# A change to a kernel

A Trainium2 kernel in Tile. Each change is traced through the code before it is run; then its result is given, and at the end why.

## The inputs

From the reference program:

~~~python
D_MODEL = 2048
BATCH = 1
SEQ = 256
DEPTH = 2
DEC_BATCH = 1
DEC_SEQ = 512
PAST_LEN = 128
N_BRANCH = 4
W_BR = D_MODEL // N_BRANCH
D_MIX = N_BRANCH * W_BR
H_GDN = 4
DK_GDN = W_BR // H_GDN
GDN_CONV = 5
GDN_CHUNK = 64
H_DIFF = 4
DV_DIFF = W_BR // H_DIFF
DQK_DIFF = DV_DIFF // 2
ROT_DIM = DQK_DIFF // 4
ROPE_THETA = 500000.0
Q_BLOCK = 128
CONV_W = 3
H_MEM = 4
D_MEM_HEAD = W_BR // H_MEM
N_MEM = 256
EPS = 1e-6
IN_SPLITS = (3 * W_BR, 2 * H_GDN, 2 * H_GDN, W_BR,
             W_BR, W_BR, W_BR, W_BR,
             W_BR, W_BR, W_BR, W_BR,
             W_BR, W_BR)
IN_COLS = sum(IN_SPLITS)
IN_SPLIT_IDX = tuple(int(i) for i in np.cumsum(IN_SPLITS)[:-1])
kernel_name = 'hybrid_gdn_diffattn_shortconv_memory_encoder'
_drawn_inputs = setup_inputs
def setup_inputs(seed: int = 0) -> dict:
    key = jax.random.key(seed)
    ks = jax.random.split(key, 20)
    nrm = jax.random.normal
    dt = jnp.exp(jax.random.uniform(ks[10], (DEPTH, 2, H_GDN), minval=math.log(1e-3), maxval=math.log(1e-1)))
    return {
        'x_prompt': nrm(ks[0], (BATCH, SEQ, D_MODEL), jnp.float32),
        'x_sample': nrm(ks[1], (DEC_BATCH, DEC_SEQ, D_MODEL), jnp.float32),
        'mem_prompt': nrm(ks[2], (BATCH, N_MEM, D_MODEL), jnp.float32),
        'mem_sample': nrm(ks[3], (DEC_BATCH, N_MEM, D_MODEL), jnp.float32),
        'norm_pre': 1.0 + 0.01 * nrm(ks[4], (DEPTH, D_MODEL), jnp.float32),
        'norm_post': 1.0 + 0.01 * nrm(ks[5], (DEPTH, D_MODEL), jnp.float32),
        'norm_mem': 1.0 + 0.01 * nrm(ks[6], (DEPTH, D_MODEL), jnp.float32),
        'w_in': nrm(ks[7], (DEPTH, D_MODEL, IN_COLS), jnp.float32) * D_MODEL ** -0.5,
        'gdn_conv': nrm(ks[8], (DEPTH, GDN_CONV, 3 * W_BR), jnp.float32) * GDN_CONV ** -0.5,
        'gdn_A_log': jnp.log(jax.random.uniform(ks[9], (DEPTH, 2, H_GDN), minval=1.0, maxval=16.0)),
        'gdn_dt_bias': jnp.log(jnp.expm1(dt)),
        'gdn_norm': 1.0 + 0.01 * nrm(ks[11], (DEPTH, DK_GDN), jnp.float32),
        'diff_lambda': 0.1 * nrm(ks[12], (DEPTH, 4, DQK_DIFF), jnp.float32),
        'diff_norm': 1.0 + 0.01 * nrm(ks[13], (DEPTH, DV_DIFF), jnp.float32),
        'conv_w': nrm(ks[14], (DEPTH, CONV_W, W_BR), jnp.float32) * CONV_W ** -0.5,
        'w_mem_kv': nrm(ks[15], (DEPTH, D_MODEL, 2 * W_BR), jnp.float32) * D_MODEL ** -0.5,
        'w_out': nrm(ks[16], (DEPTH, D_MIX, D_MODEL), jnp.float32) * D_MIX ** -0.5,
    }
def setup_inputs(seed=0):
    import zlib
    import numpy as np
    out = dict(_drawn_inputs(seed))
    spreads = {}
    factors = {'norm_pre': 2.798,
     'norm_post': 4.923,
     'norm_mem': 42.136,
     'gdn_norm': 189.685,
     'diff_norm': 200.0,
     'diff_lambda': 3.959}
    for name, (base, spread) in spreads.items():
        noise = np.random.default_rng([zlib.crc32(name.encode()), seed]).standard_normal(out[name].shape)
        drawn = base * np.exp(spread * noise) if base else spread * noise
        out[name] = __import__('jax').numpy.asarray(drawn.astype(out[name].dtype))
    for name, factor in factors.items():
        out[name] = (out[name] * factor).astype(out[name].dtype)
    return out
~~~

## The kernel

This version passes the check below. Parts that the changes do not touch are left out, as marked.

~~~python
import math
from contextlib import ExitStack
import numpy as np
import concourse.bass as bass
import concourse.tile as tile
from concourse import mybir
F32 = mybir.dt.float32
F32R = mybir.dt.float32r
I32 = mybir.dt.int32
AF = mybir.ActivationFunctionType
ALU = mybir.AluOpType
AX = mybir.AxisListType
PSUM = bass.MemoryType.PSUM
DRAM = bass.MemoryType.DRAM
P = 128
D = 2048
KT = D // P
NS, NP = 512, 256
T = NS + NP
NCH = T // P
DEPTH = 2
NMEM = 256
EPS = 1e-6
GROUPS = ((0, NS, 0, 4), (NS, NP, 4, 2))
COL = dict(aq=0, ak=512, av=1024, az=1552, bq=2064, bk=2576, bv=3088, bz=3600,
           cb=4112, cc=4624, cx=5136, cz=5648, mq=6160, mz=6672)
DECO, BETO = 1536, 1544
PARTS = dict(A=("ak", "aq", "av", "az"), B=("bq", "bk", "bv", "bz"), C=("cc", "cx", "cb", "cz"), M=("mq", "mz"))
def unit_order():
    u = [(p, h) for h in range(3) for g in "ABCM" for p in PARTS[g]]
    return u + [(p, 3) for p in PARTS["A"] + PARTS["B"] + ("cc", "cx", "mq", "mz", "cb", "cz")]
UNITS = unit_order()
UIDX = {u: i for i, u in enumerate(UNITS)}
NU = len(UNITS)
YORD = [0, 4, 8, 12, 1, 5, 9, 13, 2, 6, 10, 14, 3, 7, 15, 11]
NSLOT = 24
TICK = 0.6
class Job:
    def __init__(self, src, segs, out, done=None, ready=None, wscale=None, start=None):
        self.src, self.segs, self.out, self.done, self.ready = src, segs, out, done, ready
        self.wscale, self.start = wscale, start
        self.w = [None] * 4
class Task:
    def __init__(self, gen):
        self.gen, self.need, self.wait = gen, 0, 0
class Trunk:
    def __init__(self, ctx, tc, io):
        self.ctx, self.tc, self.nc, self.io = ctx, tc, tc.nc, io
        self.uid = 0
        self.cst = ctx.enter_context(tc.tile_pool(name="cst", bufs=1))
        self.hp = ctx.enter_context(tc.tile_pool(name="hp", bufs=KT))
        self.wp = ctx.enter_context(tc.tile_pool(name="wp", bufs=3))
        self.sm = ctx.enter_context(tc.tile_pool(name="sm", bufs=2))
        self.pp = ctx.enter_context(tc.tile_pool(name="pp", bufs=2, space=PSUM))
        self.ps = ctx.enter_context(tc.tile_pool(name="ps", bufs=4, space=PSUM))
        self.dr = ctx.enter_context(tc.tile_pool(name="dr", bufs=2, space=DRAM))
        self.tasks = []
        self.jobs = []
    def nm(self, s):
        self.uid += 1
        return f"{s}_{self.uid}"
    def small(self, m, tag, bufs=None):
        return self.sm.tile([P, m], F32, tag=tag, name=self.nm(tag), bufs=bufs)
    def psl(self):
        return self.ps.tile([P, 512], F32, tag="s", name=self.nm("s"))
    def ppt(self):
        return self.pp.tile([P, 1024], F32, tag="pp", name=self.nm("pp"))
    def sc(self, name="t"):
        return self.wk.tile([P, 774], F32, tag="t", name=self.nm(name), bufs=NSLOT)
    def sc3(self, name="t"):
        return self.sc(name)[:, :T].rearrange("p (n c) -> p n c", n=NCH)
    def hslot(self, g):
        return self.hp.tile([P, 2, GROUPS[g][1]], F32R, tag=f"h{g}", name=self.nm(f"h{g}"))
    def spawn(self, gen, front=False):
        t = Task(gen)
        if front:
            self.tasks.insert(0, t)
        else:
            self.tasks.append(t)
    def tick(self):
        room = 4
        for t in list(self.tasks):
            if t.wait > 0:
                t.wait -= 1
                continue
            if t.need > room:
                continue
            room -= t.need
            try:
                r = next(t.gen)
            except StopIteration:
                self.tasks.remove(t)
                continue
            t.need, t.wait = r if isinstance(r, tuple) else (r or 0, 0)
    def until(self, cond):
        n = 0
        while not cond():
            self.tick()
            n += 1
            assert n < 2000, "a task waits for something that never comes"
    def wload(self, i):
        if i < len(self.quarters):
            job, q = self.quarters[i]
            rf = self.wp.tile([P, 4, P], F32, tag="raw", name=self.nm("raw"))
            self.nc.sync.dma_start(rf, job.src[:, 4 * q:4 * q + 4, :])
            job.w[q] = rf
    def wsplit(self, i):
        if i >= len(self.quarters):
            return
        nc = self.nc
        job, q = self.quarters[i]
        rf = job.w[q]
        hi = self.wp.tile([P, 4, P], F32R, tag="hi", name=self.nm("hi"))
        lo = self.wp.tile([P, 4, P], F32R, tag="lo", name=self.nm("lo"))
        if job.wscale is None:
            nc.scalar.copy(hi, rf)
            nc.vector.tensor_tensor(lo, rf, hi.bitcast(F32), ALU.subtract)
        else:
            for j in range(4):
                w = job.wscale[:, 4 * q + j:4 * q + j + 1]
                nc.scalar.activation(hi[:, j, :], rf[:, j, :], AF.Copy, scale=w)
                nc.vector.scalar_tensor_tensor(lo[:, j, :], rf[:, j, :], w, hi[:, j, :].bitcast(F32),
                                               ALU.mult, ALU.subtract)
        job.w[q] = (hi, lo)
    def run_jobs(self):
        nc = self.nc
        self.quarters = [(job, q) for job in self.jobs for q in range(4)]
        for i in range(3):
            self.wload(i)
        for i in range(2):
            self.wsplit(i)
        work = 1.0
        for i, (job, q) in enumerate(self.quarters):
            if q == 0 and job.start is not None:
                job.start()
            if work >= TICK or q == 0:
                self.tick()
                work = 0.0
            work += sum(GROUPS[g][1] for g in job.segs) / T
            self.wload(i + 3)
            self.wsplit(i + 2)
            if job.ready is not None:
                self.until(lambda: job.ready(q))
            if q == 0:
                job.ps = job.out()
            hi, lo = job.w[q]
            for j in range(4):
                k = 4 * q + j
                for w, x in ((hi, 0), (hi, 1), (lo, 0)):
                    for g in job.segs:
                        o, n = GROUPS[g][:2]
                        nc.tensor.matmul(job.ps[:, o:o + n], w[:, j, :], job.H[g][k][:, x, :],
                                         start=(k == 0 and w is hi and x == 0), stop=(k == KT - 1 and w is lo))
            if q == 3 and job.done is not None:
                job.done(job.ps)
        self.until(lambda: not self.tasks)
    def job(self, src, segs, out, H, **kw):
        j = Job(src, segs, out, **kw)
        j.H = H
        self.jobs.append(j)
        return j
    def load_consts(self):
        nc, io, cst = self.nc, self.io, self.cst
        def ld(name, shape, src):
            t = cst.tile(shape, F32, name=name)
            nc.gpsimd.dma_start(t, src)
            return t
        self.nmem = cst.tile([P, DEPTH, KT], F32, name="nmem_s")
        nc.scalar.dma_start(self.nmem, io["nmem"])
        m = ld("masks_s", [P, 6, P], io["masks"])
        self.ident, self.LE, self.GT, self.GE, self.LT, self.ones = (m[:, i, :] for i in range(6))
        self.npre = ld("npre_s", [P, DEPTH, KT], io["npre"])
        self.npost = ld("npost_s", [P, DEPTH, KT], io["npost"])
        self.ropeC = ld("ropeC", [P, NS], io["rope_c"])
        self.ropeS = ld("ropeS", [P, NS], io["rope_s"])
        self.gconv = ld("gconv_s", [P, DEPTH, 12, 5], io["gconv"])
        self.cconv = ld("cconv_s", [P, DEPTH, 4, 3], io["cconv"])
        self.gn = ld("gnorm_s", [P, DEPTH], io["gnorm"])
        self.dn = ld("dnorm_s", [P, DEPTH], io["dnorm"])
        self.dtb = ld("dtb_s", [P, DEPTH, 8], io["dtb"].partition_broadcast(P))
        self.alog = ld("alog_s", [P, DEPTH, 8], io["alog"].partition_broadcast(P))
    def params(self):
        nc, cst = self.nc, self.cst
        lpt, prt = self.sc("lp"), self.sc("lpr")
        lp = lpt[:, 0:512].rearrange("p (l a c) -> p l a c", l=DEPTH, a=4)
        pr = prt[:, 0:256].rearrange("p (l a c) -> p l a c", l=DEPTH, a=2)
        nc.gpsimd.dma_start(lp, self.io["dlam"].partition_broadcast(P))
        self.gnw = cst.tile([P, DEPTH], F32, name="gnw")
        nc.vector.tensor_scalar(self.gnw, self.gn, 0.5, None, ALU.mult)
        self.dnw = cst.tile([P, DEPTH], F32, name="dnw")
        self.nA = cst.tile([P, DEPTH, 8], F32, name="nA")
        nc.scalar.activation(self.nA, self.alog, AF.Exp)
        nc.vector.tensor_scalar(self.nA, self.nA, -1.0, None, ALU.mult)
        self.nlam = cst.tile([P, DEPTH], F32, name="nlam")
        sm = cst.tile([P, DEPTH, 2], F32, name="lamsm")
        for l in range(DEPTH):
            li = 0.8 - 0.6 * math.exp(-0.3 * l)
            nc.vector.tensor_scalar(self.dnw[:, l:l + 1], self.dn[:, l:l + 1], 0.5 * (1.0 - li), None, ALU.mult)
            for j in range(2):
                nc.vector.tensor_tensor(pr[:, l, j, :], lp[:, l, 2 * j, :], lp[:, l, 2 * j + 1, :], ALU.mult)
        nc.vector.tensor_reduce(sm, pr, AX.X, ALU.add)
        nc.scalar.activation(sm, sm, AF.Exp)
        for l in range(DEPTH):
            li = 0.8 - 0.6 * math.exp(-0.3 * l)
            nc.vector.tensor_tensor(self.nlam[:, l:l + 1], sm[:, l, 1:2], sm[:, l, 0:1], ALU.subtract)
            nc.vector.tensor_scalar(self.nlam[:, l:l + 1], self.nlam[:, l:l + 1], -li, None, ALU.add)
    def rsqrt(self, s, m, tag="rs"):
        nc = self.nc
        y = self.small(m, tag + "y")
        t = self.small(m, tag + "t")
        nc.vector.tensor_scalar(y.bitcast(I32), s.bitcast(I32), 1, None, ALU.logical_shift_right)
        nc.vector.tensor_scalar(y.bitcast(I32), y.bitcast(I32), -1, 0x5F3759DF, ALU.mult, ALU.add)
        for _ in range(3):
            nc.vector.tensor_tensor(t, y, y, ALU.mult)
            nc.vector.scalar_tensor_tensor(t, t, -0.5, s, ALU.mult, ALU.mult)
            nc.vector.scalar_tensor_tensor(y, t, 1.5, y, ALU.add, ALU.mult)
        return y
    def rstd_rows(self, acc, off, width, out):
        nc = self.nc
        nch = width // P
        yield 1
        ps = self.psl()
        for n in range(nch):
            nc.tensor.matmul(ps[:, n:n + 1], acc[:, off + n * P:off + (n + 1) * P], self.ones[:, 0:1])
        s = self.small(nch, "nbs")
        nc.vector.tensor_scalar(s, ps[:, :nch], 1.0 / D, EPS, ALU.mult, ALU.add)
        y = self.rsqrt(s, nch, "nb")
        dgt = self.sc("dg")
        dg = dgt[:, :width].rearrange("p (n c) -> p n c", n=nch)
        nc.vector.tensor_tensor(dg, self.ident.unsqueeze(1).to_broadcast([P, nch, P]),
                                y.unsqueeze(2).to_broadcast([P, nch, P]), ALU.mult)
        yield 2
        for o in range(0, width, 512):
            w = min(512, width - o)
            pb = self.psl()
            nc.tensor.matmul(pb[:, :w], self.ones, dgt[:, o:o + w])
            nc.scalar.copy(out[:, off + o:off + o + w], pb[:, :w])
    def split(self, slot, t):
        nc = self.nc
        nc.scalar.copy(slot[:, 0, :], t)
        nc.vector.tensor_tensor(slot[:, 1, :], t, slot[:, 0, :].bitcast(F32), ALU.subtract)
    def memory_jobs(self):
        nc, io = self.nc, self.io
        W = 2 * NMEM
        self.kTd = [self.dr.tile([P, 4, W], F32, tag=f"kTd{l}", name=f"kTd{l}", bufs=1) for l in range(DEPTH)]
        self.vd = [self.dr.tile([P, 4, 512], F32, tag=f"vd{l}", name=f"vd{l}", bufs=1) for l in range(DEPTH)]
        H = [[], None]
        self.mem_rb, self.kv_done = None, 0
        def load():
            acc = self.sc("macc")
            mt = []
            for k in range(KT):
                t = self.sc("mem")[:, :W]
                nc.sync.dma_start(t, io["memT"][k * P:(k + 1) * P, :])
                mt.append(t)
            for q in range(4):
                for k in range(4 * q, 4 * q + 4):
                    s = self.hslot(0)
                    H[0].append(s)
                    if k % 2:
                        nc.vector.tensor_copy(s[:, 0, :], mt[k])
                        nc.gpsimd.tensor_tensor(s[:, 1, :], mt[k], s[:, 0, :].bitcast(F32), ALU.subtract)
                    else:
                        self.split(s, mt[k])
                yield 0
            for k in range(KT):
                if k == 0:
                    nc.scalar.activation(acc[:, :W], mt[k], AF.Square)
                elif k % 2:
                    sq = self.sc("msq")[:, :W]
                    nc.gpsimd.tensor_tensor(sq, mt[k], mt[k], ALU.mult)
                    nc.vector.tensor_tensor(acc[:, :W], acc[:, :W], sq, ALU.add)
                else:
                    sq = self.sc("msq")[:, :W]
                    nc.scalar.activation(sq, mt[k], AF.Square)
                    nc.gpsimd.tensor_tensor(acc[:, :W], acc[:, :W], sq, ALU.add)
                if k % 8 == 7:
                    yield 0
            rb = self.sc("mrb")
            yield from self.rstd_rows(acc, 0, W, rb)
            self.mem_rb = rb
            yield 0
            self.params()
        def evac(l, c):
            def done(ps):
                def go():
# ... lines 287 to 291 left out
                    if c < 4:
                        yield 0
                        nc.sync.dma_start(self.kTd[l][:, c, :], t[:, :W])
                        return
                    yield 1
# ... lines 297 to 301 left out
                    yield 0
                    nc.sync.dma_start(self.vd[l][:, :, (c - 4) * P:(c - 3) * P],
                                      t2[:, :W].rearrange("p (m c) -> p m c", m=4))
                self.spawn(go(), front=True)
            return done
        self.spawn(load())
        for l in range(DEPTH):
            for c in range(8):
                last = l == DEPTH - 1 and c == 7
                self.job(io["wkv"][l, c], (0,), self.ppt, H, done=evac(l, c), wscale=self.nmem[:, l, :],
                         ready=lambda q, i=8 * l + c: len(H[0]) >= 4 * q + 4 and self.kv_done >= i - 1,
                         start=(lambda: self.spawn(self.first_sample())) if last else
                               ((lambda: self.spawn(self.first_x())) if l == 0 and c == 2 else None))
    def first_x(self):
        nc, io = self.nc, self.io
        acc = self.sc("xacc")
        xs = self.xs = []
        self.x_rb = None
        for k in range(KT):
            t = self.sc("x")[:, :T]
            nc.sync.dma_start(t, io["xT"][k * P:(k + 1) * P, :])
            xs.append(t)
            if k % 2:
                yield 0
        for k in range(KT):
            if k == 0:
                nc.scalar.activation(acc[:, :T], xs[k], AF.Square)
            else:
                sq = self.sc("xsq")[:, :T]
                nc.scalar.activation(sq, xs[k], AF.Square)
                nc.gpsimd.tensor_tensor(acc[:, :T], acc[:, :T], sq, ALU.add)
            yield 0
        rb = self.sc("xrb")
        yield from self.rstd_rows(acc, 0, T, rb)
        yield 0
        for k in range(KT):
            nc.vector.scalar_tensor_tensor(xs[k], xs[k], self.npre[:, 0, k:k + 1], rb[:, :T], ALU.mult, ALU.mult)
            s = self.hslot(1)
            self.split(s, xs[k][:, NS:T])
            self.Hl[0][1].append(s)
            yield 0
        self.x_rb = rb
    def first_sample(self):
        for q in range(4):
            yield 0
            while self.x_rb is None:
                yield 0
            for k in range(4 * q, 4 * q + 4):
                s = self.hslot(0)
                self.split(s, self.xs[k][:, 0:NS])
                self.Hl[0][0].append(s)
    def decay_weights(self, l):
        nc = self.nc
        rawt = self.sc("dbraw")
        raw = rawt[:, 0:KT * 16].rearrange("p (k c) -> p k c", k=KT)
        nc.sync.dma_start(raw, self.io["wdb"][l])
        yield 0
        wt = self.wk.tile([P, 774], F32R, tag="t", name=self.nm("dbw"), bufs=NSLOT)
        w = self.dbw = wt[:, 0:KT * 32].rearrange("p (k c) -> p k c", k=KT)
        nc.scalar.copy(w[:, :, 0:16], raw)
        nc.vector.tensor_tensor(w[:, :, 16:32], raw, w[:, :, 0:16].bitcast(F32), ALU.subtract)
    def decay_products(self, l, g, H):
        nc, w = self.nc, self.dbw
        o, n = GROUPS[g][:2]
        ps = self.psl()
        for k in range(KT):
            for x in range(2):
                nc.tensor.matmul(ps[:32, :n], w[:, k, :], H[g][k][:, x, :],
                                 start=(k == 0 and x == 0), stop=(k == KT - 1 and x == 1))
        if self.dT is None:
            self.dT = self.sc("dT")
        nc.scalar.copy(self.dT[:32, o:o + n], ps[:32, :n])
# ... lines 374 to 393 left out
        be = self.small(8 * NCH, "be4", 2).rearrange("p (e n) -> p e n", e=8)
# ... lines 395 to 414 left out
    def gate(self, ps):
        nc = self.nc
        g = self.sc("gate")
        nc.scalar.activation(g[:, :T], ps[:, :T], AF.Tanh, scale=0.5)
        nc.vector.scalar_tensor_tensor(g[:, :T], g[:, :T], 1.0, ps[:, :T], ALU.add, ALU.mult)
        return g
    def head_norm_out(self, o, c, w, st, l, yi):
# ... lines 422 to 427 left out
        yield 0
        if c is not None:
            c2 = self.small(NCH, "c2")
            nc.vector.tensor_tensor(c2, c, c, ALU.mult)
            nc.vector.tensor_tensor(so, so, c2, ALU.mult)
        nc.vector.tensor_scalar(so, so, 1.0 / P, EPS, ALU.mult, ALU.add)
        r = self.rsqrt(so, NCH, "hn")
        if c is not None:
            nc.vector.tensor_tensor(r, r, c, ALU.mult)
        nc.gpsimd.tensor_tensor(o, o, r.unsqueeze(2).to_broadcast([P, NCH, P]), ALU.mult)
        while "g" not in st:
            yield 0
        g = st["g"]
# ... lines 441 to 443 left out
        for off, ln, n0, nn in GROUPS:
# ... lines 445 to 448 left out
        for (off, ln, n0, nn), pt in zip(GROUPS, pts):
            nc.vector.scalar_tensor_tensor(y[:, off:off + ln], pt[:, :ln], w, g[:, off:off + ln], ALU.mult, ALU.mult)
        yield from self.store_y(l, yi, y)
    def store_y(self, l, yi, y):
        yield 0
        self.nc.sync.dma_start(self.yd[yi], y[:, :T])
        self.ydone.add((l, yi))
    def gdn_conv(self, l, ti, ps, dst, st, flag):
# ... lines 457 to 461 left out
        nc.scalar.copy(cb[:, 516:772], ps[:, 512:768])
        acc = self.sc("cva")
        a = acc[:, 0:770]
        w = self.gconv[:, l, ti, :]
        nc.vector.tensor_scalar(a, cb[:, 0:770], w[:, 0:1], None, ALU.mult)
# ... lines 467 to 471 left out
        for (off, ln, n0, nn), s in zip(GROUPS, (0, 514)):
            nc.vector.scalar_tensor_tensor(
                dst[:, n0:n0 + nn, :], cb[:, s:s + ln].rearrange("p (n c) -> p n c", n=nn), 1.0,
                acc[:, s:s + ln].rearrange("p (n c) -> p n c", n=nn), ALU.add, ALU.mult)
        st[flag] = dst
    def A(self, l, h):
        st = {}
        def conv(flag, ti):
            return lambda ps: self.spawn(self.gdn_conv(l, ti, ps, self.sc3("a" + flag), st, flag), front=True)
        def gate(ps):
            def go():
                st["g"] = self.gate(ps)
                yield 0
            self.spawn(go(), front=True)
        return dict(ak=(lambda: self.spawn(self.gdn(l, h, st)), conv("k", 4 + h)), aq=(None, conv("q", h)),
                    av=(None, conv("v", 8 + h)), az=(None, gate))
    def gdn(self, l, h, st):
        nc = self.nc
        while l not in self.dec:
            yield 0
        dec = self.dec[l]
# ... lines 493 to 499 left out
        A = []
        for d in range(2):
# ... lines 502 to 511 left out
            A.append(a)
        while "k" not in st:
            yield 0
        k = st["k"]
# ... lines 516 to 519 left out
        for off, ln, n0, nn in GROUPS:
# ... lines 521 to 535 left out
        U = []
        for d in range(2):
            nc.vector.tensor_tensor(nD[:, d, :], dec["be"][:, 2 * h + d, :], rk2, ALU.mult)
# ... lines 539 to 543 left out
        yield 0
        while "q" not in st:
            yield 0
        q = st["q"]
# ... lines 548 to 563 left out
        for off, ln, n0, nn in GROUPS:
# ... lines 565 to 573 left out
        nc.vector.tensor_scalar(cq, rq, P ** -0.5, None, ALU.mult)
        while "v" not in st:
            yield 0
        v = st["v"]
        yield 2
        nv = self.sc3("nv")
        for off, ln, n0, nn in GROUPS:
# ... lines 581 to 583 left out
            nc.vector.tensor_tensor(nv[:, n0:n0 + nn, :], pt[:, :ln].rearrange("p (n c) -> p n c", n=nn),
                                    nE[:, n0:n0 + nn].unsqueeze(2).to_broadcast([P, nn, P]), ALU.mult)
        while "inv" not in st:
            yield 0
        o = self.sc3("ao")
        yield from self.gdn_scan(h, dec, k, q, ktok, nv, U, A, nD, nDR, o)
        yield from self.head_norm_out(o, cq, self.gnw[:, l:l + 1], st, l, h)
    def gdn_inverse(self, wt, st):
        nc, wk = self.nc, self.wk
# ... lines 593 to 600 left out
        ud = self.dr.tile([2, NCH, P, 32], F32, tag="ud", name=self.nm("ud"))
        nc.sync.dma_start(ud.rearrange("d n p c -> p d n c"), cd)
        yield 0
        ul = wk.tile([48, 32, 32], F32, tag="ul", name=self.nm("ul"), bufs=1)
        nc.sync.dma_start(ul, ud.rearrange("d n (b r) c -> (d n b) r c", b=4))
        tl = self.sc("tl")[:48]
        yield 0
# ... lines 608 to 619 left out
        xd = self.dr.tile([2, NCH, P, 32], F32, tag="xd", name=self.nm("xd"))
        nc.sync.dma_start(xd.rearrange("d n (b r) c -> (d n b) r c", b=4), ul)
        yield 0
        c2t = self.sc("c2")
        c2 = c2t[:, :2 * NCH * 32].rearrange("p (d n c) -> p d n c", d=2, n=NCH)
        nc.sync.dma_start(c2, xd.rearrange("d n p c -> p d n c"))
        yield 0
        ct = self.sc("ct")
# ... lines 628 to 644 left out
        for n in range(NCH):
            for d, R, C in pairs:
                rhs = c2[b32[R], 0, n, :] if d == 0 else ct[b32[R], n, :]
                nc.tensor.matmul(z3[b32[C], n, :], wt[d][b32[R], n, b32[C]], rhs)
        zt = self.sc("z")
# ... lines 650 to 669 left out
        for n in range(NCH):
            for d in range(2):
                R, C = h64[d], h64[1 - d]
# ... lines 673 to 679 left out
        for n in range(NCH):
            for d in range(2):
                R, C = h64[d], h64[1 - d]
                nc.tensor.matmul(w3[R, n, :], z[C, n, :], wt[d][C, n, C])
        for d in range(2):
            R, C = h64[d], h64[1 - d]
            nc.vector.tensor_copy(wt[d][R, :, C], w3[R])
        st["inv"] = True
    def gdn_scan(self, h, dec, k, q, ktok, nv, W, A, nD, nDR, o):
        nc, wk = self.nc, self.wk
        chains = [(0, [0, 1, 2, 3]), (1, [3, 2, 1, 0]), (0, [4, 5]), (1, [5, 4])]
        S = [None] * 4
        seen = set()
        def add_o(n, src, sc=None):
            if n not in seen:
                if sc is None:
                    nc.vector.tensor_copy(o[:, n, :], src)
                else:
                    nc.vector.tensor_scalar(o[:, n, :], src, sc, None, ALU.mult)
                seen.add(n)
            elif sc is None:
                nc.vector.tensor_tensor(o[:, n, :], o[:, n, :], src, ALU.add)
            else:
                nc.vector.scalar_tensor_tensor(o[:, n, :], src, sc, o[:, n, :], ALU.mult, ALU.add)
        def quad(name):
            return self.sc(name)[:, 0:512].rearrange("p (a c) -> p a c", a=4)
        for step in range(4):
            act = [(ci, d, ch[step], step == len(ch) - 1) for ci, (d, ch) in enumerate(chains) if step < len(ch)]
            r = {}
            if step == 0:
                for ci, d, n, _ in act:
                    r[ci] = nv[:, n, :]
            else:
                yield 2
                rt = quad("r")
# ... lines 715 to 730 left out
            for ci, d, n, _ in act:
                nc.tensor.matmul(pb[:, ci * P:(ci + 1) * P], W[d][:, n, :], r[ci])
            for ci, d, n, last in act:
                nc.scalar.activation(xt[:, ci, :], pb[:, ci * P:(ci + 1) * P], AF.Copy, scale=nD[:, d, n:n + 1])
                if not last:
                    nc.vector.tensor_scalar(xrt[:, ci, :], pb[:, ci * P:(ci + 1) * P], nDR[:, d, n:n + 1], None, ALU.mult)
            yield 2
            pc = {}
            for i in range(0, len(act), 2):
                pt = self.psl()
                for j, (ci, d, n, last) in enumerate(act[i:i + 2]):
                    pc[ci] = pt[:, j * 256:(j + 1) * 256]
                    if not last:
                        nc.tensor.matmul(pc[ci][:, P:2 * P], ktok[:, n, :], xrt[:, ci, :])
                    nc.tensor.matmul(pc[ci][:, 0:P], A[d][:, n, :], xt[:, ci, :])
            for ci, d, n, last in act:
                if last:
                    continue
                src = pc[ci][:, P:2 * P]
                if step == 0:
                    S[ci] = wk.tile([P, P], F32, tag=f"S{ci}", name=self.nm("S"), bufs=1)
                    nc.vector.tensor_copy(S[ci], src)
                else:
                    nc.vector.scalar_tensor_tensor(S[ci], S[ci], dec["eT"][:, 2 * h + d, n:n + 1], src,
                                                   ALU.mult, ALU.add)
# ... lines 756 to 762 left out
        for off, ln, _, _ in GROUPS:
            nc.gpsimd.tensor_tensor(t[:, off:off + ln], t[:, off:off + ln], self.ropeC[:, :ln], ALU.mult)
        yield 0
        for off, ln, _, _ in GROUPS:
# ... lines 767 to 772 left out
        st = {}
        def qk(flag, scale):
            def done(ps):
                def go():
                    t = self.sc("b" + flag)
                    nc.scalar.activation(t[:, :T], ps[:, :T], AF.Copy, scale=scale)
                    yield 0
                    yield from self.rope(t[:, :T])
                    st[flag] = t
                self.spawn(go(), front=True)
            return done
        def vdone(ps):
            def go():
                vT = self.sc("vT")
                nc.scalar.copy(vT[:, :T], ps[:, :T])
                yield 2
                v = self.sc3("bv")
                for off, ln, n0, nn in GROUPS:
                    pt = self.psl()
                    for n in range(nn):
                        nc.tensor.transpose(pt[:, n * P:(n + 1) * P], vT[:, (n0 + n) * P:(n0 + n + 1) * P], self.ident)
                    nc.scalar.copy(v[:, n0:n0 + nn, :].rearrange("p n c -> p (n c)"), pt[:, :ln])
                st["v"] = v
            self.spawn(go(), front=True)
        def gate(ps):
            def go():
                st["g"] = self.gate(ps)
                yield 0
            self.spawn(go(), front=True)
        return dict(bq=(lambda: self.spawn(self.diff(l, h, st)), qk("q", 0.125)), bk=(None, qk("k", 1.0)),
                    bv=(None, vdone), bz=(None, gate))
    def diff(self, l, h, st):
        while "k" not in st or "q" not in st:
            yield 0
        o = self.sc3("bo")
        st["n"] = 0
        t = Task(self.diff_group(l, GROUPS[0], st, o))
        self.tasks.append(t)
        yield from self.diff_group(l, GROUPS[1], st, o)
        while st["n"] < 2:
            yield 0
        yield from self.head_norm_out(o, None, self.dnw[:, l:l + 1], st, l, 4 + h)
    def diff_group(self, l, group, st, o):
        nc = self.nc
        q, k = st["q"], st["k"]
        off, ln, n0, nn = group
        for qb in range(nn):
# ... lines 820 to 823 left out
            E = [self.sc("E")[:, :ln] for _ in range(2)]
# ... lines 825 to 840 left out
            PT = self.sc("PT")
            nc.scalar.copy(PT[:, :ln], pt[:, :ln])
            while "v" not in st:
                yield 0
            yield 1
# ... lines 846 to 852 left out
    def M(self, l, h):
        nc = self.nc
        st = {}
        def start():
            kv = [self.sc("mk")[:, :2 * NMEM], self.sc("mv")[:, :512].rearrange("p (m c) -> p m c", m=4)]
            nc.sync.dma_start(kv[0], self.kTd[l][:, h, :])
            nc.sync.dma_start(kv[1], self.vd[l][:, :, h * P:(h + 1) * P])
            st["kv"] = kv
        def qdone(ps):
            def go():
                q = self.sc("mq")
                nc.scalar.copy(q[:, :T], ps[:, :T])
                st["q"] = q
                yield 0
            self.spawn(go(), front=True)
            self.spawn(self.mem(l, h, st))
        def gate(ps):
            def go():
                st["g"] = self.gate(ps)
                yield 0
            self.spawn(go(), front=True)
        return dict(mq=(start, qdone), mz=(None, gate))
    def mem(self, l, h, st):
        nc = self.nc
        scale = P ** -0.5
        while "q" not in st:
            yield 0
        q, (kT, v) = st["q"], st["kv"]
        y = None
        for p in range(3):
            g = 0 if p < 2 else 1
            yield 1
            pt = self.psl()
# ... lines 886 to 907 left out
            PT = self.sc("mPT")
            nc.scalar.copy(PT[:, :512], pq)
            while "g" not in st:
                yield 0
            yield 1
# ... lines 913 to 920 left out
    def C(self, l, i):
        nc = self.nc
        st = {}
        def cc(ps):
            def go():
                st["c"] = self.sc("cc")
                nc.scalar.copy(st["c"][:, :T], ps[:, :T])
                yield 0
            self.spawn(go(), front=True)
        def cx(ps):
            def go():
# ... lines 932 to 936 left out
                yield 0
                acc = st["a"] = self.sc("ca")
                a = acc[:, 0:769]
                w = self.cconv[:, l, i, :]
                nc.vector.tensor_scalar(a, cb[:, 0:769], w[:, 0:1], None, ALU.mult)
                for t in (1, 2):
                    nc.vector.scalar_tensor_tensor(a, cb[:, t:t + 769], w[:, t:t + 1], a, ALU.mult, ALU.add)
            self.spawn(go(), front=True)
        def cbd(ps):
            def go():
                y, acc = self.sc("cy"), st.pop("a")
                nc.vector.scalar_tensor_tensor(y[:, 0:NS], ps[:, 0:NS], 0.5, acc[:, 0:NS], ALU.mult, ALU.mult)
                nc.vector.scalar_tensor_tensor(y[:, NS:T], ps[:, NS:T], 0.5, acc[:, 513:769], ALU.mult, ALU.mult)
                st["y"] = y
                yield 0
            self.spawn(go(), front=True)
        def cz(ps):
            def go():
                g = self.gate(ps)
                y = st.pop("y")
                nc.vector.tensor_tensor(y[:, :T], y[:, :T], g[:, :T], ALU.mult)
                yield from self.store_y(l, 8 + i, y)
            self.spawn(go(), front=True)
        return dict(cc=(None, cc), cx=(None, cx), cb=(None, cbd), cz=(None, cz))
    def layer_jobs(self, l, first):
        io = self.io
        heads = {}
        H = self.Hl[l]
        self.Y[l] = [[], []]
        def part(name, h):
            g = name[0].upper()
            if (g, h) not in heads:
                heads[g, h] = getattr(self, g)(l, h)
            return heads[g, h][name]
        pss = {}
        def grab(i):
            def get():
                if i not in pss:
                    pss[i] = self.ppt()
                return pss[i]
            return get
        for gi, g in enumerate(first):
            for i in range(2):
                n, h = UNITS[i]
                s, d = part(n, h)
                def start(s=s, gi=gi, g=g, i=i):
                    if gi == 0 and i == 0:
                        self.yd = [self.dr.tile([P, T], F32, tag=f"y{k}", name=self.nm("y"), bufs=1) for k in range(KT)]
                        if s is not None:
                            s()
                    if i == 0:
                        if gi == 0:
                            self.spawn(self.decay_weights(l))
                            self.tick()
                            self.tick()
                        self.until(lambda: len(H[g]) == KT)
                        self.decay_products(l, g, H)
                        if gi == 1:
                            self.spawn(self.decays(l), front=True)
                self.job(io["wu"][l, i], (g,), grab(i), H, start=start, done=d if gi == 1 else None,
                         ready=lambda q, g=g: len(H[g]) >= 4 * q + 4)
        for i in range(2, NU):
            n, h = UNITS[i]
            s, d = part(n, h)
            if i == NU - 1:
                assert s is None
                s = lambda: self.spawn(self.y_split(l, 0))
            self.job(io["wu"][l, i], (0, 1), self.ppt, H, start=s, done=d)
        self.out_jobs(l)
    def y_split(self, l, g):
        nc = self.nc
        off, ln = GROUPS[g][:2]
        yield 0
        for i, yi in enumerate(YORD):
            while (l, yi) not in self.ydone:
                yield 0
            t = self.sc("yl")
            nc.sync.dma_start(t[:, :ln], self.yd[yi][:, off:off + ln])
            s = self.hslot(g)
            self.split(s, t[:, :ln])
            self.Y[l][g].append(s)
            if i % 4 == 3:
                yield 0
    def out_jobs(self, l):
        nc, io = self.nc, self.io
        Y = self.Y[l]
        st = dict(ys=[None] * KT, acc=None)
        def evac(m, g):
            off, ln = GROUPS[g][:2]
            def done(ps):
                def go():
                    if st["ys"][m] is None:
                        st["ys"][m] = self.sc("ys")
                    if st["acc"] is None:
                        st["acc"] = self.sc("acc")
                    y, acc = st["ys"][m][:, off:off + ln], st["acc"][:, off:off + ln]
                    nc.vector.tensor_copy(y, ps[:, off:off + ln])
                    if m == 0:
                        nc.scalar.activation(acc, ps[:, off:off + ln], AF.Square)
                    else:
                        sq = self.sc("osq")[:, :ln]
                        nc.scalar.activation(sq, ps[:, off:off + ln], AF.Square)
                        nc.gpsimd.tensor_tensor(acc, acc, sq, ALU.add)
                    if m == KT - 1:
                        self.spawn(self.finish(l, g, st))
                    yield 0
                self.spawn(go(), front=True)
            return done
        for g in range(2):
            for m in range(KT):
                start = None
                if g == 0 and m == 1:
                    start = lambda: self.spawn(self.y_split(l, 1))
                self.job(io["wo"][l, m], (g,), self.ppt, Y, start=start, done=evac(m, g),
                         ready=lambda q, g=g: len(Y[g]) >= 4 * q + 4)
    def finish(self, l, g, st):
        nc, io = self.nc, self.io
        last = l == DEPTH - 1
        off, ln = GROUPS[g][:2]
        ys = [y[:, off:off + ln] for y in st["ys"]]
        xin = io["xT"] if l == 0 else self.xd
        xout = io["yT"] if last else self.xd
        rb = self.sc("orb")
        xs = {}
        def load(m):
            if m < KT:
                xs[m] = self.sc("xl")[:, :ln]
                nc.sync.dma_start(xs[m], xin[m * P:(m + 1) * P, off:off + ln])
        load(0)
        load(1)
        yield from self.rstd_rows(st["acc"], off, ln, rb)
        yield 0
        acc = None if last else self.sc("acc2")
        for m in range(KT):
            load(m + 2)
            nc.vector.scalar_tensor_tensor(ys[m], ys[m], self.npost[:, l, m:m + 1], rb[:, off:off + ln],
                                           ALU.mult, ALU.mult)
            (nc.vector if m % 2 else nc.gpsimd).tensor_tensor(ys[m], ys[m], xs.pop(m), ALU.add)
            nc.sync.dma_start(xout[m * P:(m + 1) * P, off:off + ln], ys[m])
            if not last:
                a = acc[:, off:off + ln]
                if m == 0:
                    nc.scalar.activation(a, ys[m], AF.Square)
                else:
                    sq = self.sc("fsq")[:, :ln]
                    nc.scalar.activation(sq, ys[m], AF.Square)
                    nc.gpsimd.tensor_tensor(a, a, sq, ALU.add)
            if m % 2:
                yield 0
        if last:
            return
        rb = self.sc("orb2")
        yield from self.rstd_rows(acc, off, ln, rb)
        yield 0
        for m in range(KT):
            nc.vector.scalar_tensor_tensor(ys[m], ys[m], self.npre[:, l + 1, m:m + 1], rb[:, off:off + ln],
                                           ALU.mult, ALU.mult)
            s = self.hslot(g)
            self.split(s, ys[m])
            self.Hl[l + 1][g].append(s)
            if m % 2:
                yield 0
    def run(self):
        tc, nc = self.tc, self.nc
        self.dec, self.Y, self.ydone, self.dT = {}, {}, set(), None
        self.xd = self.dr.tile([D, T], F32, tag="xd2", name="xd2", bufs=1)
        self.Hl = [[[], []] for _ in range(DEPTH)]
        with tc.tile_pool(name="wk", bufs=1) as wk:
            self.wk = wk
            with tc.manual_schedule():
                self.load_consts()
                self.memory_jobs()
                for l in range(DEPTH):
                    self.layer_jobs(l, (1, 0) if l == 0 else (0, 1))
                self.run_jobs()
def body(tc, io):
    with ExitStack() as ctx:
        Trunk(ctx, tc, io).run()
def host_arrays(x_prompt, x_sample, mem_prompt, mem_sample, norm_pre, norm_post, norm_mem, w_in, gdn_conv,
                gdn_A_log, gdn_dt_bias, gdn_norm, diff_lambda, diff_norm, conv_w, w_mem_kv, w_out):
    def f(a):
        return np.asarray(a)
    def c(a):
        return np.ascontiguousarray(a)
    def cols(w, o, n):
        return w[:, o:o + n].reshape(KT, P, n).transpose(1, 0, 2)
    w_in, w_kv, w_o = f(w_in), f(w_mem_kv), f(w_out)
    a = {}
    a["xT"] = c(np.concatenate([f(x_sample)[0].T, f(x_prompt)[0].T], axis=1))
    a["memT"] = c(np.concatenate([f(mem_sample)[0].T, f(mem_prompt)[0].T], axis=1))
    a["wu"] = np.stack([np.stack([cols(w_in[l], COL[n] + P * h, P) for n, h in UNITS]) for l in range(DEPTH)])
    db = [DECO + 4 * d + h for h in range(4) for d in range(2)] + [BETO + 4 * d + h for h in range(4) for d in range(2)]
    a["wdb"] = c(w_in[:, :, db].reshape(DEPTH, KT, P, 16).transpose(0, 2, 1, 3))
    a["wkv"] = np.stack([np.stack([cols(w_kv[l], P * i, P) for i in range(8)]) for l in range(DEPTH)])
    rows = np.concatenate([np.arange(P) + P * k for k in YORD])
    a["wo"] = np.stack([np.stack([cols(w_o[l][rows], P * i, P) for i in range(KT)]) for l in range(DEPTH)])
    for n, v in (("npre", norm_pre), ("npost", norm_post), ("nmem", norm_mem)):
        a[n] = c(f(v).reshape(DEPTH, KT, P).transpose(2, 0, 1))
    a["gconv"] = c(f(gdn_conv).reshape(DEPTH, 5, 12, P).transpose(3, 0, 2, 1))
    a["cconv"] = c(f(conv_w).reshape(DEPTH, 3, 4, P).transpose(3, 0, 2, 1))
    a["gnorm"] = c(f(gdn_norm).T)
    a["dnorm"] = c(f(diff_norm).T)
    a["dtb"] = c(f(gdn_dt_bias).transpose(0, 2, 1).reshape(DEPTH, 8))
    a["alog"] = c(f(gdn_A_log).transpose(0, 2, 1).reshape(DEPTH, 8))
    a["dlam"] = c(f(diff_lambda))
    i = np.arange(P)
    t, s = i[:, None], i[None, :]
    a["masks"] = c(np.stack([t == s, t <= s, t > s, t >= s, t < s, t >= 0 * s], axis=1).astype(np.float32))
    inv = (500000.0 ** (-np.arange(0, 16, 2, dtype=np.float64) / 16)).astype(np.float32)
    ang = (np.arange(NS, dtype=np.float32)[None, :] * inv[:, None]).astype(np.float64)
    rc, rs = np.ones((P, NS), np.float32), np.zeros((P, NS), np.float32)
    for j in (0, 64):
        rc[j:j + 8] = rc[j + 8:j + 16] = np.cos(ang)
        rs[j:j + 8] = -np.sin(ang)
        rs[j + 8:j + 16] = np.sin(ang)
    a["rope_c"], a["rope_s"] = rc, rs
    return a
def build(arrays):
    import concourse.bacc as bacc
    nc = bacc.Bacc("TRN2", target_bir_lowering=False, num_devices=1)
    io = {n: nc.dram_tensor(n, a.shape, mybir.dt.from_np(a.dtype), kind="ExternalInput").ap() for n, a in arrays.items()}
    io["yT"] = nc.dram_tensor("yT", (D, T), F32, kind="ExternalOutput").ap()
    with tile.TileContext(nc) as tc:
        body(tc, io)
    return nc
def kernel(**inputs):
    from concourse import bass_utils
    arrays = host_arrays(**inputs)
    nc = build(arrays)
    res = bass_utils.run_bass_kernel_spmd(nc, [arrays], core_ids=[0])
    yT = np.asarray(res.results[0]["yT"])
    y_sample = np.ascontiguousarray(yT[:, :NS].T)[None]
    y_prompt = np.ascontiguousarray(yT[:, NS:].T)[None]
    return y_prompt, y_sample
~~~

## The check

Each version is built for the chip and then run in the instruction-level simulator with its race detector on. The run must end, and the outputs must be finite and agree with the reference within bounds. A version can fail by a data race, a semaphore race, a deadlock, NaN or inf, wrong values, a read of memory that it has not written, or a refusal by the build. The simulator fills memory that was never written with NaN and refuses most reads of bytes that still belong to an earlier tile. Tile gives a tile its slot at its first write; tiles of one tag take their slots in the order in which the code first writes them, while other ready work may be reordered; a deadlock over slots is found when the kernel is built. The race detector takes semaphore waits and drains, with what follows from them, as order. Queue order serves between TensorE's matmuls and transposes, except in the row-tile case below; on another engine it does not order a compute instruction's write after an earlier compute instruction's read, whatever the distance. It also counts as data races, when nothing orders them, two engines on one PSUM bank and 32-partition quadrant, reads included; two matmuls from different row tiles of one tiling mode into one bank and quadrant; and two Pool instructions in which different Q7 cores both read or both write the same 16 partitions, the cores being counted from each operand's start partition. A wait on an engine's compute instruction covers its earlier compute instructions. Most reads of SBUF or PSUM bytes last written under another tensor's name are refused, padding included.

## Change 1, to the kernel above

~~~diff
--- before.py
+++ after.py
@@ -33,7 +33,8 @@
 UIDX = {u: i for i, u in enumerate(UNITS)}
 NU = len(UNITS)
 YORD = [0, 4, 8, 12, 1, 5, 9, 13, 2, 6, 10, 14, 3, 7, 15, 11]
-NSLOT = 24
+NSLOT = 22
+NW = 4
 TICK = 0.6
 class Job:
     def __init__(self, src, segs, out, done=None, ready=None, wscale=None, start=None):
@@ -49,7 +50,7 @@
         self.uid = 0
         self.cst = ctx.enter_context(tc.tile_pool(name="cst", bufs=1))
         self.hp = ctx.enter_context(tc.tile_pool(name="hp", bufs=KT))
-        self.wp = ctx.enter_context(tc.tile_pool(name="wp", bufs=3))
+        self.wp = ctx.enter_context(tc.tile_pool(name="wp", bufs=NW))
         self.sm = ctx.enter_context(tc.tile_pool(name="sm", bufs=2))
         self.pp = ctx.enter_context(tc.tile_pool(name="pp", bufs=2, space=PSUM))
         self.ps = ctx.enter_context(tc.tile_pool(name="ps", bufs=4, space=PSUM))
@@ -125,9 +126,9 @@
     def run_jobs(self):
         nc = self.nc
         self.quarters = [(job, q) for job in self.jobs for q in range(4)]
-        for i in range(3):
+        for i in range(NW):
             self.wload(i)
-        for i in range(2):
+        for i in range(NW - 1):
             self.wsplit(i)
         work = 1.0
         for i, (job, q) in enumerate(self.quarters):
@@ -137,8 +138,8 @@
                 self.tick()
                 work = 0.0
             work += sum(GROUPS[g][1] for g in job.segs) / T
-            self.wload(i + 3)
-            self.wsplit(i + 2)
+            self.wload(i + NW)
+            self.wsplit(i + NW - 1)
             if job.ready is not None:
                 self.until(lambda: job.ready(q))
             if q == 0:
@@ -1072,7 +1073,8 @@
             nc.vector.scalar_tensor_tensor(ys[m], ys[m], self.npost[:, l, m:m + 1], rb[:, off:off + ln],
                                            ALU.mult, ALU.mult)
             (nc.vector if m % 2 else nc.gpsimd).tensor_tensor(ys[m], ys[m], xs.pop(m), ALU.add)
-            nc.sync.dma_start(xout[m * P:(m + 1) * P, off:off + ln], ys[m])
+            if m:
+                nc.sync.dma_start(xout[(m - 1) * P:m * P, off:off + ln], ys[m - 1])
             if not last:
                 a = acc[:, off:off + ln]
                 if m == 0:
@@ -1083,6 +1085,7 @@
                     nc.gpsimd.tensor_tensor(a, a, sq, ALU.add)
             if m % 2:
                 yield 0
+        nc.sync.dma_start(xout[D - P:D, off:off + ln], ys[KT - 1])
         if last:
             return
         rb = self.sc("orb2")
~~~

### Trace

**Step 1. The diff, hunk by hunk.**
- `NSLOT = 22`, `NW = 4`: tag `t` in pool `wk` goes from 24 to 22 slots of [P, 774] fp32.
- `bufs=NW` on `wp`: tags `raw`, `hi` and `lo` go from 3 to 4 slots of [P, 4, P] each.
- The `run_jobs` prologue makes 4 loads and 3 splits instead of 3 and 2.
- The `run_jobs` loop uses `wload(i + NW)` and `wsplit(i + NW - 1)`.
- `finish`, first loop: the store to `xout` at trip m now writes row block m-1 from `ys[m - 1]`.
- `finish`, after that loop: one store of rows `D - P:D` from `ys[KT - 1]`.
- PSUM pools and shapes are unchanged.

**Step 2. Space.** One weight slot is 4·128·4 = 2048 bytes per partition, and three tags grow by one: +6144. One `t` slot is 774·4 = 3096 bytes, and two go: -6192. The net is -48 bytes, and rounding each slot up to 32 bytes only increases what is freed. Space grows nowhere, so no refusal comes from it.

**Step 3. Does the deeper weight pipeline wait on itself?**
- Prologue: raw 0..3 fill four slots. Splits 0, 1, 2 read raw 0, 1, 2 and fill hi/lo 0..2. `wscale` is `self.nmem`, loaded on the scalar queue in `load_consts`, before `run_jobs`.
- Trip 0: `wload(4)` takes raw 0's slot, whose reader, split 0, is already written. `wsplit(3)` takes the fourth hi/lo slot. The matmuls use pair 0.
- Trip 1: `wload(5)` takes raw 1's slot. `wsplit(4)` takes pair 0's slot, whose matmuls were issued in trip 0.
- Middle trip 100: `wload(104)` reuses raw 100 (split in trip 97), and `wsplit(103)` reuses pair 99 (matmuls in trip 99).
- End: `if i < len(self.quarters)` and its counterpart in `wsplit` stop both.

Every slot is freed by an earlier instruction, and `job.w[q]` holds a pair before `hi, lo = job.w[q]`. This part is sound.

**Step 4. The delayed store.** Trip 0 stores nothing. Trip 1 stores block 0, trip 15 stores block 14, and the line after the loop stores block 15. All 16 blocks are written once. With `last`, the final store precedes `return`. Otherwise the second loop rewrites `ys[m]` on VectorE after the stores in code order, and Tile tracks that write after read. The layer-1 reads of `self.xd` come much later and are tracked too. An SBUF-to-DRAM copy of fp32 is legal on sync. Values do not change.

**Step 5. How many `t` tiles live at once in `finish`?** For l = 0 the second loop reads every `ys[m]`, so 16 `ys` tiles stay live throughout. In `finish(0, 0)`:
- before trip 1's load: 16 `ys`, `st["acc"]` (group 1 still adds to it), `orb`, `acc2`, xl1, xl2 = 21;
- `load(3)` makes 22;
- xl1 is consumed, leaving 21, and `fsq` makes 22.

That exactly fits, with no spare for an `osq`. An `osq` written in an evac task comes between yields, when no `fsq` is live, so it fits as well.

**Step 6. Is `finish(0, 0)` over before layer 1 starts?** A group 1 out job adds 256/768 = 0.33 per quarter, so it ticks at q = 0 and q = 2. That gives about 32 ticks over 16 jobs. `finish(0, 0)` needs about 22 resumes. It ends in time, so only `finish(0, 1)` meets layer 1.

**Step 7. `finish(0, 1)` beside layer 1's first job.** The last evac, m = 15 and g = 1, is spawned after its quarter 3. The next trip runs `job.start()` first, which spawns `decay_weights(1)` and then calls `self.tick()` twice.
- Tick 1: the evac runs and spawns `finish(0, 1)`. `decay_weights` loads `dbraw`.
- Tick 2: `decay_weights` writes `dbw` (tag `t`), after which `dbraw` is dead. `finish` issues `load(0)` and `load(1)`.
- `H[0]` is complete, so `decay_products(l, 0, H)` runs and writes `dT`, another `t` tile. If the left-out `decays` did not clear `self.dT`, the old tile would be live all the same.

`dbw` is read again, and `dT` written again, by the `gi == 1` call. That call comes behind `self.until(lambda: len(H[g]) == KT)` for g = 1, which needs the whole of `finish(0, 1)`. Both are held throughout it.

**Step 8. Count with 22 slots.**
- `rstd_rows`: the matmuls read `acc`, which then dies. Next: 16 `ys` + `dbw` + `dT` + xl0 + xl1 + `dg` = 21, and writing `orb` makes 22. After `dg` dies, 21.
- Trip m = 0: `load(2)` makes 22. The add consumes xl0 (21), and writing `acc2` makes 22.
- Trip m = 1: `load(3)` is the 23rd. Could it still proceed? xl1 is consumed by the m = 1 add on VectorE, which does not sit behind the load on the sync queue. If only the sync queue stalls, xl3 gets xl1's slot. This first excess alone need not be a cycle.
- Still m = 1: now live are 16 `ys`, `dbw`, `dT`, `orb`, `acc2`, xl2, xl3 = 22. `nc.scalar.activation(sq, ys[m], AF.Square)` must write `fsq`, the 23rd.

**Step 9. Who can free a slot for that `fsq`?**
- xl2 is freed by the m = 2 add, which is on GpSimd (`nc.vector if m % 2 else nc.gpsimd`). In code order that sits behind GpSimd's `tensor_tensor(a, a, sq, ALU.add)` of m = 1, which reads the very `fsq` that has no slot.
- xl3 is freed by the m = 3 VectorE add. That add precedes the second pass, but in code it follows `load(4)`, whose first write comes after `fsq` in tag order. If VectorE could run ahead on its own queue, would it reach that add? The m = 3 add needs only `ys[3]`, `rb` and xl3, so a scheduler that lets VectorE run ahead could free it.
- `ys`, `orb` and `acc2` end later, and `dbw` and `dT` after the whole task.

So nothing written before the `fsq` frees a slot, and under `tc.manual_schedule()`, which keeps the written order on each engine, the build finds a deadlock unless an engine that is not held up reaches one of these adds. With free running ahead of ready work it could resolve. With 24 slots the same peak of 23 fitted.

**Step 10. The other crowded phases.** `first_x` holds 16 `x`, `xacc` or `xrb`, a square or `dg`, `mrb` and evac tiles, about 21. The gdn, diff and memory heads share the same tag, but `gdn`, `gdn_inverse`, `diff_group` and `mem` are partly left out, so their peak cannot be formed. Two fewer slots can only tighten them.

**Step 11. Weighing.** The weight pipeline, the space and the moved store are all closed. The remaining fault is slot demand: 23 live `t` tiles against 22 at trip 1 of `finish(0, 1)`, held up by `dbw` and `dT`. The build would meet it before any value is computed. The doubt is whether the scheduler may run later work ahead of a blocked first write. The forecast is a deadlock over slots at build time.

Verdict before the run: it deadlocks (chance of passing: 23 in 100).

### Result

The version deadlocked.

~~~text
DeadlockException: Deadlock detected!
Tile fsq_2639_15701 (needed by I-15702, InstActivation from kernel.py::1084) is waiting for a slot of tag 't' of pool 'wk' (bufs=22); all of that tag's slots are held by acc2_2636_15690, dT_2622_15628, dbw_2617_15587, orb_2618_15590, xl_2637_15691, xl_2638_15696, ys_2056_12842, ys_2095_12979, ys_2118_13077, ys_2133_13155, ys_2148_13233, ys_2163_13311, ys_2178_13389, ys_2193_13467, ys_2208_13545, ys_2223_13623, ys_2238_13701, ys_2253_13779, ys_2268_13857, ys_2283_13935, ys_2298_14013, ys_2313_14091.
If the tiles on a line above must be live at the same time, raise bufs= for their tag or give some of them another tag.
  line 1168, in kernel: nc = build(arrays)
  line 1162, in build: with tile.TileContext(nc) as tc:
~~~

## Trying a fix

Steps 8 and 9 found this: fsq_2639 at line 1084 lacks a slot because `bufs=22` is held by 16 ys, dbw_2617, dT_2622, orb_2618, acc2_2636, xl_2637 and xl_2638. One fewer prefetched xl supplies the slot and keeps `NSLOT = 22`, which pays for the weight slots.

~~~diff
--- before.py
+++ after.py
@@ -1065,10 +1065,9 @@
                 nc.sync.dma_start(xs[m], xin[m * P:(m + 1) * P, off:off + ln])
         load(0)
-        load(1)
         yield from self.rstd_rows(st["acc"], off, ln, rb)
         yield 0
         acc = None if last else self.sc("acc2")
         for m in range(KT):
-            load(m + 2)
+            load(m + 1)
             nc.vector.scalar_tensor_tensor(ys[m], ys[m], self.npost[:, l, m:m + 1], rb[:, off:off + ln],
                                            ALU.mult, ALU.mult)
~~~

In `finish(0, 1)`, trip 1 enters with 16 ys, dbw, dT, orb, acc2 and xl1, 21 tiles. `load(2)` makes 22, the add ends xl1, and fsq makes 22 again. Later trips repeat this. Space does not change, and each block is still loaded before its add. The fit is exact. Layer 0's heads were written before the message's instruction, but layer 1's partly left-out heads may still hide a shortage. Chance of passing: 85 in 100.

The patched version passed the check.

The pass confirms that one fewer `xl` in flight leaves room for every `fsq`, and that layer 1's heads hid no shortage; the patched version was not run on a chip. The patch cures the fault for the check. It gives up the second prefetched load in `finish`, and keeps the deeper weight pipeline and the later store. `NSLOT = 23` would cover the counted peak of 23 as well. It was not run, and it takes about 3 KB per partition more than the kernel before the change, for which the printed code does not show the room.

## Why change 1 failed

A tile's first write needs a free slot of its tag, and a slot is freed only by an instruction that can still run. The rule comes from the check's slot rule and the build's message. With `NSLOT = 24` the peak of 23 live tiles fitted before the change; with 22 slots the `fsq` of trip 1 is one too many.

The last way out was the m = 3 add on VectorE. Before it comes a `wsplit` whose subtract needs `nc.scalar.copy(hi, rf)`, written on ScalarE after the waiting activation.

On a chip. The build stops while the instructions are being ordered, so no program exists and nothing reaches a chip.

The trace in hindsight. Steps 7 and 8 decided it and hold: `dbw` and `dT` are live throughout, and the count reaches its excess at trip 1.

Step 9 is false in "The m = 3 add needs only `ys[3]`, `rb` and xl3": on VectorE a `wsplit` subtract precedes it, and its `hi` copy is written on ScalarE after the blocked activation. Hence "a scheduler that lets VectorE run ahead could free it" is false too, as long as VectorE keeps its own written order, which is likely under `tc.manual_schedule()`.

The result settles that `load(3)` got its slot. Left-out lines, likely those of `decays`, cleared `self.dT`, since the second layer has a new `dT` tile. Step 10 gave "about 21" for `first_x` as an estimate and left the heads open; the patched version passed both with 22 slots.

To carry over. When a change lowers the slot count of a shared tag, or keeps more of its tiles live, count the live tiles at the busiest overlap of tasks, including tiles held across an `until`. Then check whether each instruction that would free a slot stands behind one that waits for the new tile, on its own engine's queue or through data that another engine's queue holds back.
